# A change to a kernel

A Trainium2 kernel in Tile. Each change is traced through the code before it is run; then its result is given, and at the end why.

## The inputs

From the reference program:

~~~python
D_MODEL = 1024
BATCH = 1
SEQ = 256
DEPTH = 2
MIX_WIDTH = D_MODEL
MLA_HEADS = 8
MLA_V = (MIX_WIDTH // 2) // MLA_HEADS
MLA_NOPE = 64
MLA_ROPE = 32
MLA_Q_LORA = D_MODEL // 4
MLA_KV_LORA = D_MODEL // 8
FOX_HEADS = 8
FOX_HEAD_DIM = (MIX_WIDTH // 2) // FOX_HEADS
FOX_W = FOX_HEADS * FOX_HEAD_DIM
IN_SPLITS = (MLA_Q_LORA, MLA_KV_LORA, MLA_ROPE, FOX_W, FOX_W, FOX_W, FOX_HEADS)
IN_COLS = sum(IN_SPLITS)
Q_BLOCK = 128
ROPE_THETA = 10000.0
D_FF = D_MODEL * 7 // 2
N_EXPERTS = 8
TOP_K = 2
EPS = 1e-6
DEPTH_2 = 1
HEAD_DIM = 64
RWKV_HEADS = 8
RWKV_DIM = RWKV_HEADS * HEAD_DIM
LORA_W = 64
LORA_A = 64
LORA_G = 128
RWKV_COLS = 3 * RWKV_DIM + LORA_W + LORA_A + LORA_G
ATTN_PATTERNS = ((128, 1), (512, 4), (2048, 16))
ATTN_HEADS_PER_GROUP = 4
ATTN_HEADS = ATTN_HEADS_PER_GROUP * len(ATTN_PATTERNS)
ATTN_DIM = ATTN_HEADS * HEAD_DIM
ATTN_COLS = 3 * ATTN_DIM
ATTN_OUT_DIM = ATTN_HEADS_PER_GROUP * HEAD_DIM
ROT_DIM = HEAD_DIM // 4
ROPE_THETA_2 = 500000.0
def setup_inputs(seed=0):
    out = dict(first_inputs(seed))
    for name, value in second_inputs(seed + 1).items():
        if name != "x":
            out[name + "_2"] = value
    return out
def setup_inputs(seed=0):
    import zlib
    import numpy as np
    out = dict(_drawn_inputs(seed))
    spreads = {}
    factors = {'q_norm_g': 3.171,
     'norm1_g_2': 2.999,
     'a_gate0_2': 2.722,
     'gn_w_2': 25.458,
     'gn_b_2': 22.396,
     'q_norm_g_2': 6.99,
     'k_norm_g_2': 8.0,
     'b_merge_2': 6.474,
     'b_router_group_2': 33.715,
     'b_router_expert_2': 38.968,
     'norm2_g_2': 7.449}
    for name, (base, spread) in spreads.items():
        noise = np.random.default_rng([zlib.crc32(name.encode()), seed]).standard_normal(out[name].shape)
        drawn = base * np.exp(spread * noise) if base else spread * noise
        out[name] = jnp.asarray(drawn.astype(out[name].dtype))
    for name, factor in factors.items():
        out[name] = (out[name] * factor).astype(out[name].dtype)
    return out
~~~

## The kernel

This version passes the check below. Parts that the changes do not touch are left out, as marked.

~~~python
import itertools
import math
from contextlib import ExitStack, nullcontext
import numpy as np
import concourse.bass as bass
import concourse.tile as tile
from concourse import mybir
FT = mybir.dt.float32
FR = mybir.dt.float32r
I32 = mybir.dt.int32
AF = mybir.ActivationFunctionType
OP = mybir.AluOpType
AX = mybir.AxisListType
PSUM = bass.MemoryType.PSUM
P = 128
D = 1024
T = 256
NC = D // P
# ... lines 19 to 34 left out
def _consts():
    cols, at, n = [], {}, 0
    def put(name, a):
# ... lines 38 to 41 left out
        at[name] = (n, a.shape[1])
        n += a.shape[1]
        cols.append(a)
# ... lines 45 to 50 left out
def _consts1():
    cols, at, n = [], {}, 0
    def put(name, a):
        nonlocal n
        a = np.asarray(a, np.float32)
        at[name] = (n, a.shape[1])
        n += a.shape[1]
        cols.append(a)
# ... lines 59 to 70 left out
def _consts2():
    cols, at, n = [], {}, 0
    def put(name, a):
        nonlocal n
        a = np.asarray(a, np.float32)
        at[name] = (n, a.shape[1])
        n += a.shape[1]
        cols.append(a)
# ... lines 79 to 84 left out
def _consts4():
    cols, at, n = [], {}, 0
    def put(name, a):
        nonlocal n
        a = np.asarray(a, np.float32)
        at[name] = (n, a.shape[1])
        n += a.shape[1]
        cols.append(a)
# ... lines 93 to 108 left out
    for d in range(2):
        ms = []
        for m in (1, 2, 4, 8, 16):
            same = s32 // (2 * m) == t32 // (2 * m)
            lo, hi = (s32, t32) if d == 0 else (t32, s32)
            ms.append(same & ((lo // m) % 2 == 0) & ((hi // m) % 2 == 1))
# ... lines 115 to 118 left out
def _consts3():
    cols, at, n = [], {}, 0
    def put(name, a):
        nonlocal n
        a = np.asarray(a, np.float32)
        at[name] = (n, a.shape[1])
        n += a.shape[1]
        cols.append(a)
# ... lines 127 to 142 left out
class Ring:
# ... lines 144 to 147 left out
    def add(self, pool, slots, until=None, last=False, width=4096):
        self.sources.insert(len(self.sources) if last else 0, [pool, slots, 0, until, width])
    def plan(self, view, parts):
        self.queue.append((view, parts))
    def pump(self, limit=None):
        while self.issued < len(self.queue) and self.issued != limit:
# ... lines 154 to 162 left out
            self.live.append(view(t))
            self.held.append(src)
# ... lines 165 to 168 left out
    def free(self, n=1, at=0):
        for _ in range(n):
            self.held.pop(at)[2] -= 1
        self.pump()
class Kern:
    def __init__(self, tc, I, out, ctx):
        self.tc, self.nc, self.I, self.out, self.ctx = tc, tc.nc, I, out, ctx
        nc = self.nc
        self.const = ctx.enter_context(tc.tile_pool(name="const", bufs=1))
        self.ringp = ctx.enter_context(tc.tile_pool(name="ring", bufs=NRING))
        self.ring = Ring(nc, nc.sync)
        self.ring.add(self.ringp, NRING, width=4160)
# ... lines 181 to 200 left out
    def vector_rows(self, pool, eng, names, tag="vr"):
        rows = pool.tile([P, P], FT, name="vr", tag=tag, bufs=1)
        r, at = 0, []
        for name in names:
# ... lines 205 to 207 left out
            at.append((name, r, k, a.shape[0] if len(a.shape) > 1 else 1))
            r += k
        return rows, r, at
    def vector_cols(self, psum, rows, r, at, tag="vps"):
# ... lines 212 to 229 left out
    def start(self):
# ... lines 231 to 241 left out
        with tc.tile_pool(name="xld", bufs=2) as xp, tc.tile_pool(name="xps", bufs=2, space=PSUM) as pp:
# ... lines 243 to 255 left out
            self.load_positions(nc.sync, I["positions"], scratch)
            self.rope2 = self.c2.tile([P, 2, T], FT, tag="rope2", name="rope2")
            scratch2 = xp.tile([P, 3, T], FT, tag="rs", name="rs", bufs=2)
            self.load_positions(nc.sync, I["positions_2"], scratch2)
            self.fb = self.b1d.tile([P, 2, 8], FT, name="fb")
            nc.sync.dma_start(out=self.fb, in_=bass.AP(
                tensor=I["fox_forget_b"].tensor, offset=I["fox_forget_b"].offset, ap=[[0, P], [1, 16]]))
            self.ring.pump()
            self.vector_cols(pp, *first)
            self.ada_prep()
            for t in range(NT):
                for c0 in range(0, NC, 4):
                    ps = pp.tile([P, 4, P], FT, name="xps", tag="xps")
                    for c in range(4):
                        nc.tensor.transpose(ps[:, c], xs[t][:, (c0 + c) * P:(c0 + c + 1) * P], self.ident)
                    nc.vector.tensor_copy(self.xT[:, c0:c0 + 4, t * P:(t + 1) * P], ps)
            self.vector_cols(pp, *second)
            self.rope_table(scratch, self.c("invf1"), self.c("sgn1"), self.rope1)
            self.rope_table(scratch2, self.c("invf2"), self.c("sgn2"), self.rope2)
            self.preload(AF.Sqrt, self.rope2[:, 1])
    def stat(self, pool, ps, src, first, last, scale=1.0, tag="sq", bufs=2):
        sq = pool.tile([P, T], FT, tag=tag, name="sq", bufs=bufs)[:, :src.shape[-1]]
        self.nc.scalar.activation(sq, src, AF.Square, scale=scale)
        self.nc.tensor.matmul(ps, self.c("ones"), sq, start=first, stop=last)
    def stat_end(self, r, ps, n, eps):
        self.nc.scalar.activation(r, ps, AF.Sqrt, bias=eps, scale=1.0 / n)
        self.nc.vector.reciprocal(r, r)
    def token_stat(self, pool, sums, c, scale=1.0, tag="sq", bufs=2):
        acc, ps = sums
        sq = pool.tile([P, T], FT, tag=tag, name="sq", bufs=bufs) if c else acc
        self.nc.scalar.activation(sq, self.xT[:, c], AF.Square, scale=scale)
        one = self.c("ones")[:, 0:1]
        if c == NC - 1:
            self.token_sums(ps, acc, one, True, False)
            self.token_sums(ps, sq, one, False, True)
        elif c:
            self.nc.vector.tensor_add(acc, acc, sq)
    def token_sums(self, ps, x, w, first, last):
        for t in range(NT):
            self.nc.tensor.matmul(ps[:, t], x[:, t * P:(t + 1) * P], w, start=first and t == 0, stop=last,
                                  skip_group_check=True)
    def token_rstd(self, r, ps, n, eps):
        self.nc.scalar.activation(r, ps, AF.Sqrt, bias=eps, scale=1.0 / n)
        self.nc.vector.reciprocal(r, r)
    def spread(self, pool, ps, r, tag="ht", bufs=2):
        d = pool.tile([P, T], FT, tag=tag, name="diag", bufs=bufs)
        for t in range(NT):
            dt = d[:, t * P:(t + 1) * P]
            if t:
                self.nc.scalar.activation(dt, self.ident, AF.Copy, scale=r[:, t:t + 1])
            else:
                self.nc.vector.tensor_scalar(dt, self.ident, r[:, t:t + 1], None, op0=OP.mult)
            self.nc.tensor.matmul(ps[:, t * P:(t + 1) * P], self.c("ones"), dt, start=True, stop=True)
        return ps
    def rstd(self, pool, psum, groups, eps):
        G, vec = len(groups), self.nc.vector
        ps = psum.tile([P, G, NT, 1], FT, tag="n", name="rps", bufs=1)
        r = pool.tile([P, G, NT], FT, tag="rstd", name="rstd", bufs=2)
        for i, chunks in enumerate(groups):
            for j, ch in enumerate(chunks):
                sq = pool.tile([P, T], FT, tag="sq", name="sq", bufs=2)
                self.nc.scalar.activation(sq, ch, AF.Square)
                self.token_sums(ps[:, i], sq, self.c("ones")[:, 0:1], i == j == 0, j == len(chunks) - 1)
            self.nc.scalar.activation(r[:, i], ps[:, i, :, 0], AF.Sqrt, bias=eps, scale=1.0 / (P * len(chunks)))
        vec.reciprocal(r, r)
        ps = psum.tile([P, G, T], FT, tag="n", name="rps", bufs=1)
        return [self.spread(pool, ps[:, i], r[:, i]) for i in range(G)]
    def preload(self, func, after=None):
        if after is None:
            self.nc.scalar.activation(self.dummy, self.epst, func)
        else:
            self.nc.scalar.activation(self.dummy, after[:, 0:1], func, bias=self.epst, scale=0.0)
    def rms_mod(self, h, c, g1, shift, r):
        self.nc.vector.scalar_tensor_tensor(h[:, c], self.xT[:, c], g1[:, c:c + 1], r, op0=OP.mult, op1=OP.mult)
        self.nc.scalar.activation(h[:, c], h[:, c], AF.Identity, bias=shift[:, c:c + 1])
    def rms_mod_parts(self, *args):
        for hs in self.rms_mod_iter(*args):
            pass
        return hs
    def rms_mod_iter(self, pool, tmp, psum, g1, shift):
# ... lines 336 to 347 stand in the diff
    def split(self, hi, lo, src):
        self.nc.scalar.activation(hi, src, AF.Copy)
        self.nc.vector.tensor_tensor(lo, src, hi.bitcast(FT), op=OP.subtract)
    def split_w(self, pool, W, n0, m, bufs=4):
        K = W.shape[1]
        parts = [t[:, :K * m].rearrange("p (k m) -> p k m", k=K) for t in self.pair(pool, [P, 1024], "ws", bufs)]
        self.split(*parts, W[:, :, n0:n0 + m])
        return parts
    def product(self, ps, a, b, start, stop, **kw):
        pe = self.nc.tensor
        pe.matmul(ps, a[0], b[0], start=start, stop=False, **kw)
        pe.matmul(ps, a[0], b[1], start=False, stop=False, **kw)
        pe.matmul(ps, a[1], b[0], start=False, stop=stop, **kw)
    def shared(self, ps, i, a, b, start, stop):
        self.product(ps, a, b, start and i == 0, stop, skip_group_check=True)
    def gemm3(self, ps, w, h):
        K = w[0].shape[1]
        for k in range(K):
            self.product(ps, [x[:, k] for x in w], [x[:, k] for x in h], k == 0, k == K - 1)
    def gemm_t(self, ps, W, n0, m, h, ks=None):
        K = W.shape[1]
        for k in range(K):
            self.nc.tensor.matmul(ps, W[:, k, n0:n0 + m], h[:, k], start=(k == 0), stop=(k == K - 1))
    def ada_prep(self):
        nc = self.nc
        self.cpad = self.b1d.tile([P, NC, 32], FT, name="cpad")
        nc.vector.memset(self.cpad, 0.0)
        nc.scalar.activation(self.cpad[:, :, 0], self.vec["c"][0], AF.Silu)
        self.mod = [self.b1c.tile([P, 48], FT, name=f"mod{l}") for l in range(2)]
        self.g1 = [self.b1c.tile([P, 2, NC], FT, name=f"g1_{l}") for l in range(2)]
    def ada_step(self, *args):
        for _ in self.ada_iter(*args):
            pass
    def ada_iter(self, l, j, pool, psum, tag="g", at=0):
        nc = self.nc
# ... lines 383 to 388 stand in the diff
        self.ring.free(at=at)
        row = pool.tile([P, P], FT, tag="arow", name="arow")
        nc.scalar.activation(row, ps[:, :P], AF.Copy)
        yield
        ps2 = psum.tile([P, 512], FT, tag=tag, name="aps2")
        nc.tensor.transpose(ps2[:, :P], row, self.ident)
        self.ada_end(l, j, ps2[:, 0:P:32])
    def ada_sums(self, l, j, W, acc, k0, k1):
        vec = self.nc.vector
        for k in range(k0, k1):
            c = self.cpad[:, k, 0:1]
            if k:
                vec.scalar_tensor_tensor(acc, W[:, k], c, acc, op0=OP.mult, op1=OP.add)
            else:
                vec.tensor_scalar(acc, W[:, k], c, None, op0=OP.mult)
    def ada_sums_end(self, l, j, acc, pool, psum):
        nc = self.nc
        ps = psum.tile([P, 2, P], FT, tag="a", name="aps", bufs=1)
        for g in range(4):
            nc.tensor.matmul(ps[32 * g:32 * g + 32, 0], self.c("ones")[:, :32], acc[:, g * P:(g + 1) * P],
                             start=True, stop=True)
        row = pool.tile([P, P], FT, tag="arow", name="arow")
        nc.scalar.activation(row, ps[:, 0], AF.Copy)
        nc.tensor.transpose(ps[:, 1], row, self.ident)
        self.ada_end(l, j, ps[:, 1, 0:P:32])
    def ada_end(self, l, j, ps):
        nc = self.nc
        nc.vector.tensor_add(self.mod[l][:, 4 * j:4 * j + 4], ps, self.vec["ada_b"][l][:, 4 * j:4 * j + 4])
        for which, (sc, name) in enumerate(((1, "attn_norm_g"), (4, "ffn_norm_g"))):
            if j == 2 * sc + 1:
                nc.vector.scalar_tensor_tensor(self.g1[l][:, which], self.mod[l][:, 8 * sc:8 * sc + 8], 1.0,
                                               self.vec[name][l], op0=OP.add, op1=OP.mult)
    def load_positions(self, eng, positions, s):
        eng.dma_start(out=s[:, 0].bitcast(I32), in_=bass.AP(
            tensor=positions.tensor, offset=positions.offset, ap=[[0, P], [1, T]]))
    def rope_table(self, s, invf, sgn, out):
        nc = self.nc
        pi, ang, k = s[:, 0].bitcast(I32), s[:, 1], s[:, 2]
        nc.vector.tensor_copy(k, pi)
        nc.vector.tensor_scalar(ang, k, invf, None, op0=OP.mult)
        nc.vector.tensor_scalar(k, ang, 1.0 / TWO_PI, None, op0=OP.mult)
        nc.vector.tensor_scalar(k, k, ROUND, None, op0=OP.add)
        nc.vector.tensor_scalar(k, k, -ROUND, None, op0=OP.add)
        nc.vector.scalar_tensor_tensor(ang, k, -PI_A, ang, op0=OP.mult, op1=OP.add)
        nc.vector.scalar_tensor_tensor(ang, k, -PI_B, ang, op0=OP.mult, op1=OP.add)
        nc.vector.tensor_scalar(ang, ang, 3.1415925, -3.1415925, op0=OP.min, op1=OP.max)
        nc.scalar.activation(out[:, 1], ang, AF.Sin)
        nc.scalar.activation(k, ang, AF.Sin, scale=0.5)
        nc.vector.tensor_mul(k, k, k)
        nc.vector.tensor_scalar(out[:, 0], k, -2.0, 1.0, op0=OP.mult, op1=OP.add)
        nc.vector.tensor_scalar(out[:, 1], out[:, 1], sgn, None, op0=OP.mult)
def _spread(n, what):
    m = len(what)
    return {i: what[i * m // n] for i in range(n) if i * m // n != (i + 1) * m // n}
class Block1(Kern):
    ADA0 = 2, 3, 0, 1
    def plan_mixer(self, l, fill, second=lambda: None):
        I = self.I
        w = I["w_in"][l]
        f = lambda t: t[:, :3584].rearrange("p (c n) -> p c n", c=NC)
        self.ring.plan(f, [(lambda t: f(t)[:, :, 0:416], w[:, 0:416].rearrange("(c p) n -> p c n", p=P))])
        second()
        self.ring.plan(
            lambda t: (t[:, :1536].rearrange("p (c n) -> p c n", c=2), t[:, 1536:2560]),
            [(lambda t: t[:, :1536].rearrange("p (c n) -> p c n", c=2),
              I["w_uq"][l].rearrange("(c p) n -> p c n", p=P)),
             (lambda t: t[:, 1536:2560], I["w_ukv"][l])])
        fill(1)
        self.colblocks(w, 416, 928)
        fill(2)
        self.colblocks(w, 928, 1440)
        fill(2)
        self.colblocks(w, 1440, 1960, 520)
        fill(2)
    def out_norm(self, pool, psum, src, g):
        nc = self.nc
        r, = self.rstd(pool, psum, [[src[:, j] for j in range(4)]], self.epst)
        dst = self.pair(pool, [P, 4, T], "on")
        for j in range(4):
            o = pool.tile([P, T], FT, tag="ht", name="on", bufs=2)
            nc.vector.scalar_tensor_tensor(o, src[:, j], g[:, j:j + 1], r, op0=OP.mult, op1=OP.mult)
            self.split(dst[0][:, j], dst[1][:, j], o)
        return dst
    def mixer(self, l, WA, pool, keep, psum, fill):
        nc, ring = self.nc, self.ring
        act, vec, pool_e, pe = nc.scalar, nc.vector, nc.gpsimd, nc.tensor
        mod = self.mod[l]
        def mm(shape, name, tag="sc", bufs=2):
            return psum.tile(shape, FT, tag=tag, name=name, bufs=bufs)
        def g(shape, name):
            return psum.tile(shape, FT, tag="g", name=name)
        if l == 0:
            ps = psum.tile([P, NT, 1], FT, tag="n", name="rps", bufs=1)
            acc = keep.tile([P, T], FT, tag="sqs", name="sqs")
            for c in range(NC):
                self.token_stat(keep, (acc, ps), c)
            self.token_rstd(self.rt[:, 0], ps[:, :, 0], D, self.epst)
        pa, pb = g([P, 2, T], "pa"), g([P, 2, T], "pb")
        w = []
        def pieces(n):
            for _ in range(n):
                k = 2 * len(w)
                if k < 6:
                    w.append(self.split_w(self.wsp, WA[:, k:k + 2], 0, 448, 3))
                else:
                    w.append([pool.tile([P, 2, 512], FR, tag=t, name="ws")[:, :, :448] for t in ("vm", "vf")])
                    self.split(*w[-1], WA[:, k:k + 2, :448])
        def products(k):
            for m, ps in enumerate((pa[:, 0], pa[:, 1], pb[:, 0], pb[:64, 1])):
                self.shared(ps, m % 2, [x[:, k % 2, m * P:min(m * P + P, 448)] for x in w[k // 2]],
# ... lines 499 to 526 stand in the diff
        act.activation(c3[:, 2], pb[:, 0], AF.Copy)
        cos, sin = self.rope1[:, 0], self.rope1[:, 1]
        kr = pool.tile([P, 2, T], FT, tag="rt", name="kr")[:32]
        vec.tensor_mul(kr[:, 0], pb[0:32, 1], cos[0:32])
        vec.tensor_mul(kr[:, 1], pb[32:64, 1], sin[32:64])
        vec.tensor_add(kr[:, 0], kr[:, 0], kr[:, 1])
        k96 = pool.tile([96, 8, T], FT, tag="k96", name="k96")
        pool_e.tensor_copy(k96[64:96], kr[:, 0, None, :].to_broadcast([32, 8, T]))
        WQ, WKV = ring.get()
        wq8 = WQ.rearrange("p c (h n) -> p c h n", h=8)
        wkv8 = WKV.rearrange("p (h n) -> p h n", h=8)
        qw = pool.tile([P, 2, 1024], FT, tag="qw", name="qw")
        kw = pool.tile([P, 512], FT, tag="kw", name="kw")
        v4 = lambda k, o, n: qw[:, k, o:o + 8 * n].rearrange("p (h n) -> p h n", h=8)
        for k in range(2):
            sw = v4(k, 256, 32)
            vec.tensor_copy(v4(k, 0, 32), wq8[:, k, :, 64:96])
            vec.tensor_copy(sw[:, :, 0:16], wq8[:, k, :, 80:96])
            vec.tensor_copy(sw[:, :, 16:32], wq8[:, k, :, 64:80])
            vec.tensor_copy(v4(k, 512, 64), wq8[:, k, :, 0:64])
        vec.tensor_copy(kw.rearrange("p (h n) -> p h n", h=8), wkv8[:, :, 0:64])
        rq, rk = self.rstd(keep, psum, [[c3[:, 0], c3[:, 1]], [c3[:, 2]]], self.epst)
        for j in range(3):
            gn = self.vec["q_norm_g"][l][:, j:j + 1] if j < 2 else self.vec["kv_norm_g"][l]
            vec.scalar_tensor_tensor(c3[:, j], c3[:, j], gn, rq if j < 2 else rk, op0=OP.mult, op1=OP.mult)
        q96 = pool.tile([96, 8, T], FT, tag="q96", name="q96")
        for gr in range(2):
            rt = pool.tile([P, 2, T], FT, tag="rt", name="rt")
            px = mm([P, 2, T], "px")
            for i in range(2):
                for k in range(2):
                    o = 256 * i + P * gr
                    pe.matmul(px[:, i], qw[:, k, o:o + P], c3[:, k], start=(k == 0), stop=(k == 1))
            vec.tensor_mul(rt[:, 0], px[:, 0], cos)
            vec.tensor_mul(rt[:, 1], px[:, 1], sin)
            for j in range(4):
                b = slice(32 * j, 32 * j + 32)
                vec.tensor_add(q96[64:96, 4 * gr + j], rt[b, 0], rt[b, 1])
        for hp in range(4):
            pn = mm([P, 2, T], "pn")
            for k in range(2):
                pe.matmul(pn[:, 0], qw[:, k, 512 + P * hp:512 + P * hp + P], c3[:, k], start=(k == 0), stop=(k == 1))
            pe.matmul(pn[:, 1], kw[:, P * hp:P * hp + P], c3[:, 2], start=True, stop=True)
            for j in range(2):
                act.activation(q96[0:64, 2 * hp + j], pn[64 * j:64 * j + 64, 0], AF.Copy)
                vec.tensor_copy(k96[0:64, 2 * hp + j], pn[64 * j:64 * j + 64, 1])
        vm = pool.tile([P, NT, 512], FT, tag="vm", name="vm")
        for t in range(NT):
            pv = mm([P, 512], "pv")
            pe.matmul(pv, c3[:, 2, t * P:(t + 1) * P], wkv8[:, :, 64:128], start=True, stop=True)
            act.activation(vm[:, t], pv, AF.Copy)
        ring.free()
        fill(1)
        cm = self.c("causal")
        parts = ((0, P, 0, P), (P, 384, P, T))
        def attend(score, V, scale, name, between=lambda: None):
            oT = pool.tile([P, 4, T], FT, tag="oT", name="oT")
            for hp in range(4):
                s = pool.tile([P, 2, 384], FT, tag="s", name="s", bufs=3)
                mx = pool.tile([P, 4, 2, 2], FT, tag="mx", name="mx", bufs=4)
                for j in range(2):
                    ps = mm([P, 512], "sc")
                    for i, (o0, o1, q0, k1) in enumerate(parts):
                        score(ps, 2 * hp + j, o0, o1, q0, k1)
                        vec.tensor_tensor_reduce(s[:, j, o0:o1], ps[:, o0:o1], cm[:, T - k1:], 1.0, NEG,
                                                 op0=OP.add, op1=OP.max, accum_out=mx[:, 0, j, i:i + 1])
                vec.tensor_scalar(mx[:, 1], mx[:, 0], -scale, None, op0=OP.mult)
                for j in range(2):
                    for i, (o0, o1, q0, k1) in enumerate(parts):
                        act.activation(s[:, j, o0:o1], s[:, j, o0:o1], AF.Exp, bias=mx[:, 1, j, i:i + 1], scale=scale,
                                       accum_out=mx[:, 2, j, i:i + 1])
                vec.reciprocal(mx[:, 3], mx[:, 2])
                po = mm([P, 512], "po", "po", 1)
                for j in range(2):
                    hh, b = 2 * hp + j, 64 * j
                    for i, (o0, o1, q0, k1) in enumerate(parts):
                        vec.tensor_scalar(s[:, j, o0:o1], s[:, j, o0:o1], mx[:, 3, j, i:i + 1], None, op0=OP.mult)
                    pt = mm([P, 512], "pt", "pt")
                    for q in range(3):
                        pe.transpose(pt[:, q * P:(q + 1) * P], s[:, j, q * P:(q + 1) * P], self.ident)
# ... lines 607 to 614 left out
            return self.out_norm(keep, psum, oT, self.vec[name][l])
# ... lines 616 to 625 left out
        for dst in (qf, kf):
            W = ring.get()
# ... lines 628 to 634 left out
        W = ring.get()
# ... lines 636 to 642 left out
        pv = [g([P, 512], "fv") for _ in range(NT)]
# ... lines 644 to 658 left out
        act.activation(z[:, 1], z[:, 1], AF.Ln, bias=1.0)
        vec.scalar_tensor_tensor(z[:, 2], z[:, 0], 0.0, z[:, 1], op0=OP.min, op1=OP.subtract)
# ... lines 661 to 664 left out
        f8 = keep.tile([P, T], FT, tag="ht", name="f8", bufs=2)[:8]
# ... lines 666 to 670 left out
        on = attend(fox, vf, 0.125, "fox_out_g", lambda: self.mixer_out(l, on, keep, psum))
        return on
    def mixer_end(self, l, on, pool, psum):
        ps = psum.tile([P, NT, 1], FT, tag="n", name="rps", bufs=1)
        lg = None
        if l:
            vec, sh = self.nc.vector, [P, NC, 8]
            w = pool.tile([P, 2, NC, 8], FT, tag="sq", name="rwg", bufs=2)
            vec.tensor_tensor(w[:, 0], self.rw1, self.g1[l][:, 1, :, None].to_broadcast(sh), op=OP.mult)
# ... lines 680 to 686 left out
        self.mixer_out(l, on, pool, psum, (pool.tile([P, T], FT, tag="sqs", name="sqs"), ps), lg)
# ... lines 688 to 692 left out
    def residual(self, ps, c, g, tok=slice(0, T)):
        x = self.xT[:, c, tok]
        self.nc.vector.scalar_tensor_tensor(x, ps, g[:, c:c + 1], x, op0=OP.mult, op1=OP.add)
    def mixer_out(self, l, on, pool, psum, sums=None, lg=None):
        def stats(c):
            if lg is not None:
                self.token_sums(lg[0], self.xT[:, c], lg[1][:, c], c == 0, c == NC - 1)
            self.token_stat(pool, sums, c)
        W = self.ring.get()
# ... lines 702 to 723 left out
    def ffn(self, l, hs, psum, pool):
        nc, pe = self.nc, self.nc.tensor
        def ada(i):
            if i not in self.ADA:
                yield
                yield
                return
            W = self.ring.get()
            acc = pool.tile([P, 512], FT, tag="acc", name="acc")
            self.ada_sums(*self.ADA[i], W, acc, 0, 4)
            yield
# ... lines 735 to 737 left out
            yield
        hid = self.pair(pool, [P, 28, T], "hid")
        turns = itertools.count()
        def parts(W, n0, m):
            own = next(turns) % 4 == 3
            return self.split_w(pool if own else self.wsp, W, n0, m, 1 if own else 3)
        for n in range(14):
            W = self.ring.get()
            more = ada(n)
            pgs = [psum.tile([P, 2, T], FT, tag="g", name="pg") for _ in range(2)]
# ... lines 748 to 756 left out
            for m in range(2):
# ... lines 758 to 767 left out
                next(more)
# ... lines 769 to 771 left out
        for n in range(7):
            W = self.ring.get()
# ... lines 774 to 779 left out
            for i in range(4):
# ... lines 781 to 791 left out
                if i % 2:
                    next(more)
        self.token_rstd(self.rt[:, 0], sums[1][:, :, 0], D, self.epst)
    def plan_block1(self):
        I = self.I
        def ada(l, j, end=12):
            js = iter(range(j, end))
            def fill(n):
                for _, j in zip(range(n), js):
# ... lines 801 to 806 left out
        for j in self.ADA0[:3]:
# ... lines 808 to 812 left out
        self.plan_mixer(0, ada(0, 4, self.DONE), lambda: ada0(self.ADA0[3]))
# ... lines 814 to 817 left out
    def block1_dense(self, ring1=lambda: None):
        with self.tc.tile_pool(name="b1w", bufs=1) as self.wsp:
            self.dense(ring1)
    def dense(self, ring1):
        tc = self.tc
        def ada(l, j, pool, psum, end=12, tag="g"):
            js = iter(range(j, end))
            def fill(n):
                for _, j in zip(range(n), js):
                    self.ada_step(l, j, pool, psum, tag)
            return fill
        def mix(l):
            with tc.tile_pool(name="b1", bufs=1) as keep, tc.tile_pool(name="ps1", bufs=2, space=PSUM) as psum:
                with tc.tile_pool(name="b1a", bufs=1) as pool:
                    if l == 0:
                        for j in self.ADA0[:3]:
                            self.ada_step(0, j, pool, psum)
                    WA = self.ring.get()
                    on = self.mixer(l, WA, pool, keep, psum, (lambda n: None) if l else ada(0, 4, pool, psum, self.DONE))
                if l:
                    ring1()
                self.mixer_end(l, on, keep, psum)
# ... lines 840 to 842 left out
        with tc.tile_pool(name="b1f", bufs=1) as pool, tc.tile_pool(name="ps1f", bufs=2, space=PSUM) as psum:
            hs = self.rms_mod_parts(pool, pool, psum, self.g1[0][:, 1], self.mod[0][:, 24:32])
            self.ffn(0, hs, psum, pool)
        mix(1)
class Moe(Block1):
# ... lines 848 to 886 left out
    def slots(self, pool, psum, oh, E, between=lambda: None):
# ... lines 888 to 910 left out
    def token_major(self, pool, psum, h):
        nc = self.nc
        ht = pool.tile([P, NT, D], FT, name="htok")
        for c0 in range(0, NC, 4):
            for t in range(NT):
# ... lines 916 to 918 left out
                nc.scalar.copy(ht[:, t, c0 * P:(c0 + 4) * P], ps)
            yield ht
# ... lines 921 to 927 left out
    def moe1(self):
        tc, ring = self.tc, self.ring
        nc, pe, vec, act = self.nc, self.nc.tensor, self.nc.vector, self.nc.scalar
        E, CAP = 8, CAP1
        with ExitStack() as ctx:
            keep = ctx.enter_context(tc.tile_pool(name="m1k", bufs=1))
# ... lines 934 to 942 left out
            parts, todo, slot = [], iter(work), [None]
            def ahead():
                for e, s, n, k in todo:
                    if k == 0:
                        slot[0] = ring.get()
                    parts.append(self.split_w(keep, slot[0][:, k:k + 2], 0, 512, 3) if s < 2 else
                                 self.split_w(keep, slot[0][:, k:k + 1], 0, D, 3))
# ... lines 950 to 952 left out
            with tc.tile_pool(name="m1r", bufs=1) as rp:
                r = self.spread(rp, psum.tile([P, 512], FT, tag="gu", name="rps")[:, :T], self.rt[:, 0])
                h = rp.tile([P, NC, T], FT, tag="h", name="h")
                chunks = iter(range(NC))
                def between():
                    for c in chunks:
                        self.rms_mod(h, c, self.g1[1][:, 1], self.mod[1][:, 24:32], r)
                        return
                oh, m = self.top2(keep, self.lg1, E, between)
                for _ in chunks:
                    assert False
                TM = self.token_major(keep, psum, h)
                next(TM)
                sel, pos = self.slots(keep, psum, oh, E, ahead)
                ht = next(TM)
# ... lines 968 to 974 left out
            def gather(e, c0):
# ... lines 976 to 978 left out
                for c in range(4):
                    for t in range(NT):
                        pe.matmul(ps[:, c], ht[:, t, (c0 + c) * P:(c0 + c + 1) * P], GT[0][:, t],
                                  start=(t == 0), stop=(t == NT - 1))
                self.split(xs[0][:, c0:c0 + 4], xs[1][:, c0:c0 + 4], ps)
            def scatter_table(e):
# ... lines 985 to 993 left out
                late.append((2, transposes))
# ... lines 995 to 1005 left out
            G = self.gates(keep, oh, m, E)
            over = self.most(keep, psum, sel, E)
            for e, s, n, k in work:
                if s < 2 and k == 0:
                    if s == 0:
                        gu = []
                    gu.append(psum.tile([P, 512], FT, tag="gu", name="gu"))
                if s == 2 and n == k == 0:
                    acc = [psum.tile([P, 512], FT, tag="acc", name="acc", bufs=2) for _ in range(2)]
# ... lines 1015 to 1027 left out
                if s == 1 and k == 6:
# ... lines 1029 to 1038 left out
                    late.append((1, transposes))
# ... lines 1040 to 1072 left out
            self.overflow(over, E, CAP, 28, ht, pos, sel, G, self.I["moe_w_gate"][0], self.I["moe_w_up"][0],
                          self.I["moe_w_down"][0], add, again)
    def overflow(self, over, E, cap, nf, ht, pos, sel, G, wg, wu, wd, add, end=None, scale=None):
# ... lines 1076 to 1079 left out
        with tc.If(most > cap):
            with tc.tile_pool(name="ov", bufs=1) as pool, tc.tile_pool(name="ovp", bufs=4, space=PSUM) as psum, \
                    tc.tile_pool(name="ovd", bufs=1, space=bass.MemoryType.DRAM) as dpool:
# ... lines 1083 to 1087 left out
                with tc.For_i(0, E) as e:
# ... lines 1089 to 1092 left out
                    for r in range(passes):
# ... lines 1094 to 1103 left out
                        for c in range(NC):
                            ps = psum.tile([P, 512], FT, tag="f", name="fx")
                            for t in range(NT):
                                pe.matmul(ps[:, :P], ht[:, t, c * P:(c + 1) * P], oh[:, t],
# ... lines 1108 to 1116 left out
                        xs.append(x)
                        gs.append(g)
                        ys.append(y)
                    with tc.For_i(0, nf) as f:
# ... lines 1121 to 1127 left out
                        for r in range(passes):
                            ps = [psum.tile([P, 512], FT, tag="f", name="fh") for _ in range(2)]
# ... lines 1130 to 1144 left out
        return psum.tile([P, NT, 2], FT, tag=tag, name="nps", bufs=bufs)
    def norm_stats(self, pool, sums, c0, **kw):
        for c in range(c0, c0 + 2):
            sq = pool.tile([P, T], FT, name="sq", **kw)
            self.nc.scalar.activation(sq, self.xT[:, c], AF.Square)
            self.token_sums(sums, sq, self.gg[:, c], c == 0, c == NC - 1)
    def norms(self, sums):
# ... lines 1152 to 1157 left out
        act.activation(r, a, AF.Sqrt, bias=self.epst, scale=1.0 / D)
        vec.reciprocal(self.rt, self.rt)
class Block2(Moe):
# ... lines 1161 to 1166 left out
        r, at = 0, {}
# ... lines 1168 to 1183 left out
        cols, rows, r, at = self.vec2
# ... lines 1185 to 1236 left out
    def hsum(self, psum, src, n, name, tag):
        out = []
        for j in range(0, n, 2):
# ... lines 1240 to 1242 left out
            out.append(ps)
# ... lines 1244 to 1249 left out
    def hspread(self, psum, rows, n, name, tag):
        out = []
        for j in range(0, n, 2):
# ... lines 1253 to 1256 left out
            out.append(ps)
        return out
    def rwkv(self, hs, pool, tmp, pg, psum, late):
# ... lines 1260 to 1262 left out
        def tl(shape, tag, bufs=1):
# ... lines 1264 to 1266 left out
        def shifted(W, m, dst, ci):
            ps = pg.tile([P, 512], FT, tag="g", name="sh")
            self.gemm3(ps[:, :T], self.split_w(tmp, W, m * P, P, 2), hs)
# ... lines 1270 to 1274 left out
        W = ring.get()
        xx = tmp.tile([P, 2, T], FT, tag="xx", name="xx")
# ... lines 1277 to 1279 left out
        w0, w1 = (tl([P, 4096], "w", 2) for _ in range(2))
# ... lines 1281 to 1285 left out
        for i, dst in enumerate((r, k, v)):
            W = ring.get()
# ... lines 1288 to 1291 left out
        xw = tmp.tile([64, T], FT, tag="xw", name="xw")
# ... lines 1293 to 1299 left out
        for d in range(2):
            for m in range(4):
                ps = psum.tile([P, 512], FT, tag="n", name="ag")
                pe.matmul(ps[:, :T], UP[64:128, d, m * P:(m + 1) * P], xx[64:128, 0], start=True, stop=True)
                act.activation(a[:, d, m], ps[:, :T], AF.Sigmoid, bias=V["a_gate0_2"][:, 4 * d + m:4 * d + m + 1])
# ... lines 1305 to 1313 left out
        t1 = tmp.tile([P, 4, T], FT, tag="t1", name="t1")
# ... lines 1315 to 1338 left out
        yield
        pool, psum, early, after = late
# ... lines 1341 to 1350 left out
        def te(shape, tag, bufs=1):
            return early.tile(shape, FT, tag=tag, name=tag, bufs=bufs)
        def prep(d, ch, n):
# ... lines 1354 to 1360 left out
            E = te([P, 3, 4, 64], "E")
# ... lines 1362 to 1507 left out
        for n in range(8):
            if n + AHEAD < 8:
                ahead.append(prep(*jobs[n + AHEAD], n + AHEAD))
# ... lines 1511 to 1519 left out
        act.activation(rn, self.hrows(psum, t1, 4, "va", "c"), AF.Sqrt, bias=self.gneps[0:32], scale=1.0 / 64)
# ... lines 1521 to 1528 left out
    def dilated(self, hs, pool, pg, psum):
# ... lines 1530 to 1534 left out
        def tl(shape, tag, bufs=1):
            return pool.tile(shape, FT, tag=tag, name=tag, bufs=bufs)
        qk = []
        for which, gname in (("q", "q_norm_g_2"), ("k", "k_norm_g_2")):
            x = tl([P, 6, T], "aq" + which)
            sq = tl([P, 6, T], "asq")
            for b in range(2):
                W = ring.get()
                first = which == "q" and b == 0
                if first:
                    pq = [pg.tile([P, 2, T], FT, tag="g", name="qp") for _ in range(2)]
# ... lines 1546 to 1561 left out
            act.activation(rn, self.hrows(psum, sq, 6, "an", "n"), AF.Sqrt, bias=self.epst[0:32], scale=1.0 / 64)
# ... lines 1563 to 1573 left out
            qk.append(x)
            yield
        q, k = qk
        v = tl([P, NT, 768], "av")
        for b in range(2):
            W = ring.get()
            pv = [pg.tile([P, 512], FT, tag="g", name="vp") for _ in range(NT)]
# ... lines 1581 to 1589 left out
        yield
# ... lines 1591 to 1593 left out
        for i in (0, 2, 1, 3):
# ... lines 1595 to 1598 left out
                ps = psum.tile([P, NT, T], FT, tag="at", bufs=4, name="as")
# ... lines 1600 to 1611 left out
            for t in range(NT):
                act.activation(s[:, t], s[:, t], AF.Exp, bias=st[:, 0, i, t:t + 1], scale=0.125,
# ... lines 1614 to 1616 left out
            for g in range(3):
                ps = psum.tile([P, 2, T], FT, tag="at", bufs=4, name="apt")
# ... lines 1619 to 1621 left out
                pT.append(tl([P, 2, T], "apT", 3))
                (act.copy if g % 2 else vec.tensor_copy)(pT[g], ps)
            po = psum.tile([P, NT, 64], FT, tag="at", bufs=4, name="apo")
# ... lines 1625 to 1633 left out
            yield
        ps = psum.tile([P, 2, T], FT, tag="at", bufs=4, name="aot")
# ... lines 1636 to 1639 left out
    def merge_gates(self, psum, sg, b0, b1, product):
        nc, ring = self.nc, self.ring
        for b in range(b0, b1):
            W = ring.get()
            for m in range(4):
# ... lines 1645 to 1647 left out
                nc.scalar.activation(sg[:, c], ps, AF.Tanh, bias=self.bm[:, c:c + 1], scale=0.5)
            ring.free()
    def merge(self, psum, pool, rw, sg, psum2):
        nc, vec, ring = self.nc, self.nc.vector, self.ring
        where = itertools.cycle("vk")
        def parts(W, k0, n0, m):
            w = rw.tile([P, 2, 4, m], FR, tag=next(where), name="ws")
# ... lines 1655 to 1663 left out
        ring.free(at=2)
        hi = pool.tile([P, NC, T], FR, tag="h", name="mg")
        for c in range(0, NC, 2):
# ... lines 1667 to 1672 left out
            nc.scalar.activation(hi[:, c:c + 2], m, AF.Copy, scale=0.5)
        ring.free(at=2)
        lo = [x.tile([P, 4, T], FR, tag=t, name="mg1") for x, t in ((rw, "g"), (pool, "yr"))]
        for c in range(0, NC, 2):
            vec.scalar_tensor_tensor(lo[c // 4][:, c % 4:c % 4 + 2], sg[:, c:c + 2], 0.5, hi[:, c:c + 2].bitcast(FT),
                                     op0=OP.mult, op1=OP.subtract)
        r = self.spread(pool, psum2.tile([P, 512], FT, name="r1")[:, :T], self.rt[:, 0], "ya", 1)
        for c in range(NC):
            vec.scalar_tensor_tensor(self.xT[:, c], self.xT[:, c], self.fg[:, 0, c:c + 1], r, op0=OP.mult, op1=OP.mult)
        self.preload(AF.Sqrt, hi[:, NC - 1].bitcast(FT))
        sums = pool.tile([P, T], FT, tag="c2", name="sqs"), psum2.tile([P, NT, 1], FT, name="rps")
        lg = psum2.tile([P, NT, 36], FT, name="pl")
        def stats(c):
            self.token_sums(lg, self.xT[:, c], self.rw2[:, c], c == 0, c == NC - 1)
            self.token_stat(pool, sums, c, tag="ya", bufs=1)
        for n, W in enumerate(WO):
            for m in range(4):
                c = 4 * n + m
                ps = psum.tile([P, 512], FT, tag="g", name="w2")
                for k in range(NC):
                    if k % 4 == 0:
                        w = parts(W, k, m * P, P)
                    self.product(ps[:, :T], (w[:, 0, k % 4], w[:, 1, k % 4]), (hi[:, k], lo[k // 4][:, k % 4]),
                                 k == 0, k == NC - 1)
                vec.tensor_add(self.xT[:, c], self.xT[:, c], ps[:, :T])
# ... lines 1698 to 1705 left out
    def block2_mix(self, right, left):
        tc = self.tc
        rw = self.rw = left.enter_context(tc.tile_pool(name="rw", bufs=1))
        with ExitStack() as ctx:
# ... lines 1710 to 1715 left out
            B = ctx.enter_context(ExitStack())
# ... lines 1717 to 1719 left out
            with ExitStack() as A:
                pa = A.enter_context(tc.tile_pool(name="b2pa", bufs=2, space=PSUM))
                da = A.enter_context(tc.tile_pool(name="da", bufs=1))
                h = self.b2.tile([P, NC, T], FT, tag="h", name="h")
                hs = self.pair(da, [P, NC, T], "hs")
                with tc.manual_schedule():
                    r = self.spread(da, pg.tile([P, 512], FT, tag="g", name="rps")[:, :T], self.rt[:, 1], "diag", 1)
                    for c in range(NC + 1):
                        if c < NC:
                            self.nc.vector.scalar_tensor_tensor(h[:, c], self.xT[:, c], self.fg[:, 1, c:c + 1],
# ... lines 1730 to 1734 left out
                for _ in self.dilated(hs, da, pg, pa):
                    pass
                R = self.rwkv(hs, rw, da, pg, pa, late)
                next(R)
                self.merge_gates(pg, sg, 0, GATES, lambda ps, W, n: self.gemm3(
                    ps, self.split_w(da, W, n, P, 2), hs))
            late.append(B.enter_context(tc.tile_pool(name="rwj", bufs=1)))
            late.append(B.enter_context(tc.tile_pool(name="b2pd", bufs=2, space=PSUM)))
            E = B.enter_context(ExitStack())
            late.append(E.enter_context(tc.tile_pool(name="rwe", bufs=1)))
            self.ringz = right.enter_context(ExitStack())
            def slots(n):
                self.ring.add(self.ringz.enter_context(tc.tile_pool(name="ringz", bufs=n, side="right")), n)
# ... lines 1748 to 1752 left out
            late.append(after)
# ... lines 1754 to 1757 left out
            for _ in R:
                pass
# ... lines 1760 to 1786 left out
    def moe2(self):
        tc, ring = self.tc, self.ring
        nc, pe, vec, act = self.nc, self.nc.tensor, self.nc.vector, self.nc.scalar
        E, CAP, NQ = 32, CAP2, 8
        with ExitStack() as ctx:
            keep = ctx.enter_context(tc.tile_pool(name="m2k", bufs=1))
# ... lines 1793 to 1795 left out
            self.xtok = self.xT.rearrange("p c t -> p (c t)").rearrange("p (t d) -> p t d", t=NT)
            ht = keep.tile([P, NT, D], FT, name="htok")
            rows = []
            for t in range(NT):
                for c0 in range(0, NC, 4):
                    ps = psum.tile([P, 512], FT, tag="acc" if t else "gu2", name="htp", bufs=2)
                    for c in range(4):
                        pe.transpose(ps[:, c * P:(c + 1) * P], self.xT[:, c0 + c, t * P:(t + 1) * P], self.ident)
                    act.activation(ht[:, t, c0 * P:(c0 + 4) * P], ps, AF.Copy, scale=self.rt[:, 0, t:t + 1])
                    rows.append((self.xtok[:, t, c0 * P:(c0 + 4) * P], ps))
# ... lines 1806 to 1810 left out
            m = keep.tile([P, NT], FT, name="gm")
            w = keep.tile([P, NT, 4], FT, name="gw4")
            og = keep.tile([P, NT, 4], FT, name="og")
            ix = keep.tile([P, NT], FT, name="gi")
# ... lines 1815 to 1821 left out
            le = keep.tile([P, NT, 4, 8], FT, name="le")
            vec.tensor_tensor(le, lg[:, :, 4:36].rearrange("p t (g e) -> p t g e", g=4),
                              og[:, :, :, None].to_broadcast([P, NT, 4, 8]), op=OP.add)
            oh, mm = self.top2(keep, le.rearrange("p t g e -> p t (g e)"), E)
            sel, pos = self.slots(keep, psum, oh, E)
# ... lines 1827 to 1838 left out
            def gather(x, GT, c0, n=4):
                ps = psum.tile([P, n, P], FT, tag="gu", name="xps")
                for c in range(n):
                    for t in range(NT):
                        pe.matmul(ps[:, c], ht[:, t, (c0 + c) * P:(c0 + c + 1) * P], GT[:, t],
# ... lines 1844 to 1873 left out
            for q in range(NQ):
                ps = [psum.tile([P, 512], FT, tag="gu2", name="gu2", bufs=2) for _ in range(2)]
                for s in range(2):
                    for k in range(0, NC, 2):
                        if q == s == 0 and k < 6:
                            gather(x, GT, k + 2, 2)
                        W = ring.get()
# ... lines 1881 to 1885 left out
                    if s == 0 and q == 0:
                        vec.tensor_tensor(w, lg4, m[:, :, None].to_broadcast([P, NT, 4]), op=OP.subtract)
                        act.activation(w, w, AF.Exp)
                        gp = keep.tile([P, NT], FT, name="gp")
                        vec.tensor_reduce(gp, w, axis=AX.X, op=OP.add)
                        vec.reciprocal(gp, gp)
                        G = self.gates(keep, oh, mm, E, scale=gp)
                        over = self.most(keep, psum, sel, E)
# ... lines 1894 to 1909 left out
                acc = [psum.tile([P, 512], FT, tag="acc", name="acc", bufs=2) for _ in range(2)]
# ... lines 1911 to 1915 left out
                if q + 1 < NQ:
                    for f in range(4):
                        W = ring.get()
# ... lines 1919 to 1928 left out
                else:
                    for o in range(2):
                        for f in range(0, 4, 2):
                            W = ring.get()
# ... lines 1933 to 1947 left out
            self.overflow(over, E, CAP, 4, ht, pos, sel, G, self.I["w_gate_2"][0], self.I["w_up_2"][0],
                          self.I["w_down_2"][0], add, lambda *_: [write(o) for o in range(2)], scale=g2)
def program(tc, I, out):
    with ExitStack() as ctx:
        K = Block2(tc, I, out, ctx)
        K.plan_block1()
        n0 = len(K.ring.queue)
        K.plan_moe1()
        n1 = len(K.ring.queue)
        K.plan_b2()
        K.plan_b2b()
        K.plan_b2c()
        K.plan_moe2()
        K.xT = K.const.tile([P, NC, T], FT, name="xT")
        with ExitStack() as C2:
            K.c2 = C2.enter_context(tc.tile_pool(name="c2", bufs=1, side="right"))
            with tc.tile_pool(name="b1c", bufs=1) as K.b1c:
                with ExitStack() as X:
                    K.ring.add(X.enter_context(tc.tile_pool(name="ringx", bufs=2, side="right")), 2, n1, True, 4160)
                    def ring1():
                        K.ring.add(X.enter_context(tc.tile_pool(name="ringy", bufs=3, side="right")), 3, n1)
                        K.ring.pump()
                    with tc.tile_pool(name="b1d", bufs=1) as K.b1d:
                        K.start()
                        K.block1_dense(ring1)
                    with tc.manual_schedule():
                        K.moe1()
            K.ring.sources = [s for s in K.ring.sources if s[3] is None]
            with ExitStack() as L2:
                K.block2_mix(C2, L2)
                with tc.manual_schedule():
                    K.moe2()
# ... lines 1980 to 1987 left out
def kernel(**inputs):
# ... lines 1989 to 2001 left out
    for i, (shape, dtype) in enumerate(_OUTS):
        dt = _mybir.dt.from_np(_np.dtype(dtype))
        outs.append(nc.dram_tensor(f"out_{i}_dram", shape, dt, kind="ExternalOutput").ap())
# ... lines 2005 to 2008 left out
~~~

## The check

Each version is built for the chip and then run in the instruction-level simulator with its race detector on. The run must end, and the outputs must be finite and agree with the reference within bounds. A version can fail by a data race, a semaphore race, a deadlock, NaN or inf, wrong values, a read of memory that it has not written, or a refusal by the build. The simulator fills memory that was never written with NaN and refuses most reads of bytes that still belong to an earlier tile. Tile gives a tile its slot at its first write; tiles of one tag take their slots in the order in which the code first writes them, while other ready work may be reordered; a deadlock over slots is found when the kernel is built.

## Change 1, to the kernel above

~~~diff
--- before.py
+++ after.py
@@ -336,12 +336,16 @@
         nc = self.nc
         r = self.spread(tmp, psum.tile([P, 512], FT, tag="n", name="rps", bufs=1)[:, :T], self.rt[:, 0])
         hi, lo = self.pair(pool, [P, NC, T], "hs")
-        for c in range(NC):
-            t = tmp.tile([P, T], FT, tag="ht", name="ht", bufs=2)
-            nc.vector.scalar_tensor_tensor(t, self.xT[:, c], g1[:, c:c + 1], r, op0=OP.mult, op1=OP.mult)
-            nc.scalar.activation(hi[:, c], t, AF.Identity, bias=shift[:, c:c + 1])
-            nc.vector.scalar_tensor_tensor(lo[:, c], t, shift[:, c:c + 1], hi[:, c].bitcast(FT),
-                                           op0=OP.add, op1=OP.subtract)
+        ts = []
+        for c in range(NC + 1):
+            if c < NC:
+                ts.append(tmp.tile([P, T], FT, tag="ht", name="ht", bufs=2))
+                nc.vector.scalar_tensor_tensor(ts[c], self.xT[:, c], g1[:, c:c + 1], r, op0=OP.mult, op1=OP.mult)
+                nc.scalar.activation(hi[:, c], ts[c], AF.Identity, bias=shift[:, c:c + 1])
+            if c:
+                b = c - 1
+                nc.vector.scalar_tensor_tensor(lo[:, b], ts[b], shift[:, b:c], hi[:, b].bitcast(FT),
+                                               op0=OP.add, op1=OP.subtract)
             yield hi, lo
     def pair(self, pool, shape, tag, bufs=1):
         return [pool.tile(shape, FR, tag=tag + x, name=tag + x, bufs=bufs) for x in "hl"]
@@ -383,6 +387,8 @@
         W = self.ring.get()
         ps = psum.tile([P, 512], FT, tag=tag, name="aps")
         for k in range(NC):
+            if k == NC // 2:
+                yield
             for g in range(4):
                 nc.tensor.matmul(ps[32 * g:32 * g + 32, :P], self.cpad[:, k], W[:, k, g * P:(g + 1) * P],
                                  start=(k == 0), stop=(k == NC - 1))
@@ -499,28 +505,31 @@
                             [x[:, k] for x in hs], k == 0, k == NC - 1)
         with self.tc.manual_schedule() if l == 0 else nullcontext():
             H = self.rms_mod_iter(pool, keep, psum, self.g1[l][:, 0], mod[:, 0:8])
-            for _ in range(4):
+            A = self.ada_iter(0, self.ADA0[3], keep, psum, "sc", at=1) if l == 0 else iter(())
+            K = iter(range(NC))
+            def some(n, f, it):
+                for _, k in zip(range(n), it):
+                    f(k)
+            for _ in range(5):
                 hs = next(H)
             vec.tensor_copy(WA[:, :, 416:432], WA[:, :, 400:416])
             vec.tensor_copy(WA[:, :, 432:448], WA[:, :, 384:400])
-            pieces(2)
-            if l == 0:
-                A = self.ada_iter(0, self.ADA0[3], keep, psum, "sc", at=1)
-                next(A)
-            for k in range(1):
-                products(k)
-            for _ in A if l == 0 else ():
+            next(A, None)
+            pieces(1)
+            some(1, products, K)
+            next(A, None)
+            pieces(1)
+            some(1, products, K)
+            for _ in A:
                 pass
-            for _ in range(2):
-                next(H)
+            next(H)
+            next(H)
             pieces(1)
-            for k in range(1, 4):
-                products(k)
-            for _ in range(2):
-                next(H)
+            some(2, products, K)
+            for _ in H:
+                pass
             pieces(1)
-            for k in range(4, NC):
-                products(k)
+            some(NC, products, K)
         ring.free()
         c3 = pool.tile([P, 3, T], FT, tag="c3", name="c3")
         act.activation(c3[:, 0:2], pa, AF.Copy)
~~~

### Trace

**1. Hunks in order.**
- Hunk 1, `rms_mod_iter`: loop of NC + 1 = 9 trips; `lo[:, b]` trails `hi[:, c]` by one trip. Touches tag "ht" (2 slots), "hs" pairs, `shift`, `g1`, `r`; 9 yields instead of 8.
- Hunk 2, `ada_iter`: a new `yield` at k == 4, inside the accumulation into `aps`.
- Hunk 3, `mixer`: `A` is created earlier, and is an empty iterator for l = 1; `K` and `some` hand out product indices; the first `next(H)` loop runs 5 times instead of 4; `pieces`, `products` and the ada parts are interleaved anew.

**2. "ht" slots over the nine trips.** Does the lag need a third slot? `spread` first takes one "ht" tile for `diag`, read by its two matmuls. Trip 0 writes ts[0] in the other slot. Trip 1 writes ts[1], which waits for those diag matmuls, already issued, and then issues the `lo[:, 0]` read of ts[0]. Trip 2 writes ts[2] in the slot of ts[0], whose last reader was issued in trip 1. Trip 4: ts[4] replaces ts[2], whose last reader `lo[:, 2]` came in trip 3. Trip 7: ts[7] replaces ts[5], read last in trip 6. Trip 8 writes no ts and issues `lo[:, 7]` with ts[7] and `shift[:, 7:8]`. Every release precedes the write that needs it, so two slots are enough.

**3. Index of the shift.** `shift[:, b:c]` with b = c - 1 is one column, [P, 1], the same column that `hi[:, b]` took as bias. The operands are SBUF tensors and a per-partition scalar, on VectorE, as in the removed form. The shapes agree.

**4. `rms_mod_parts`.** It drains the generator with `for hs in ...: pass`, so nine yields instead of eight do not matter; trip 8 completes `lo[:, 7]` before the return.

**5. The new yield in `ada_iter`.** Can products land inside the open group in `aps` and clear its written bits? The Trainium skill's PSUM page says that a `first_mm` matmul clears bits over the bank and the quadrants written. `aps` is a [P, 512] fp32 tile, a whole 2 KiB bank, under tag "sc". `products` writes `pa` and `pb` under tag "g", in other tiles and so other banks. Inside `aps` each g writes its own 32-partition quadrant with start at k = 0 only. The split after k = 3 therefore leaves the four open groups intact. `ada_step` drains the generator, so its extra yield is harmless.

**6. Ring order.** On the first `next(A, None)`, `self.ring.get()` takes the W for `ADA0[3]`, after WA, as before. No `ring.get` stands between that and the second `next`, which reaches `self.ring.free(at=at)` with at = 1 while WA is held at 0. The third drain runs the transpose and `ada_end`. For l = 1, `iter(())` with default None does nothing.

**7. Product indices.** Does `zip(range(n), it)` lose an element of K? The range is asked first, so it ends before `it` is drawn. The calls give k = 0; then 1; then 2 and 3; then 4 to 7. `pieces` gives w[0], w[1], w[2] from `wsp` (3 slots) and w[3] from "vm"/"vf". products(0) and products(1) use w[0]; 2 and 3 use w[1], made before; 4 to 7 use w[2] and w[3], both made before. At products(2), `hs` holds lo up to 5; before products(4) the `for _ in H` loop finishes lo 6 and 7. All product operands exist in time.

**8. Who writes `shift` before `hi` reads it?** In the mixer the call is `self.rms_mod_iter(pool, keep, psum, self.g1[l][:, 0], mod[:, 0:8])`, so shift column c is column c of `self.mod[l]`. For l = 0, `mod` is filled by `ada_end`: `self.mod[l][:, 4 * j:4 * j + 4]`. `ADA0 = 2, 3, 0, 1`. `dense` runs `for j in self.ADA0[:3]: self.ada_step(0, j, pool, psum)`, hence j = 2, 3, 0, which writes columns 8–11, 12–15 and 0–3. Columns 4–7 belong to j = 1, which is `ADA0[3]`, the generator `A`. `fill` is `ada(0, 4, ...)`, which starts at j = 4 and does not supply them either.

**9. The fifth trip against A.** The first loop is now `for _ in range(5): hs = next(H)`, which runs c = 0, 1, 2, 3, 4. Trips 0 to 3 read columns 0–3, written. Trip 4 issues `nc.scalar.activation(hi[:, c], ts[c], AF.Identity, bias=shift[:, c:c + 1])` with `mod[:, 4:5]`. At that point `A` has not even been started: the first `next(A, None)` follows the two WA copies, and `ada_end` for j = 1 is only reached in `for _ in A: pass`, after products(1). The old code made only four calls to `next(H)` before A was drained.

**10. Are columns 4–7 initialised elsewhere?** `ada_prep` creates `self.b1c.tile([P, 48], FT, name=f"mod{l}")` and memsets only `cpad`. No printed line writes columns 4–7 earlier. Could Tile move the read behind the later write? The read is traced first, so the dependency is write-after-read: `ada_end` waits for the activation, not the reverse; l = 0 is moreover under `manual_schedule`. The bias operand is thus a column never written, on every schedule.

**11. Consequence.** If the simulator let the read pass, NaN fill would go into `hi[:, 4]`. The `lo[:, 4]` trip, c = 5, comes after A and would use the proper shift, but subtracts that `hi`; products(4) would carry the NaN into `pa` and `pb`. For l = 1 `iter(())` leaves no such gap, since `mod[1]` is not built by A.

**12. Weighing.** Slots, PSUM groups, ring order and product indices close. The certain fault, and the first met, is the ScalarE bias read of `mod0` column 4 ahead of `ada_end(0, 1, ...)`. The forecast is a read of never-written memory; the same event seen through its fill value would be NaN, the nearest alternative.

Verdict before the run: it reads memory that it has not written, or goes out of bounds (chance of passing: 3 in 100).

### Result

The version read memory that it had not written, or went out of bounds.

~~~text
RuntimeError: Attempt to read data for sbuf tensor mod0_132 (id: 30) accessed memory that's uninitialized
~~~

## Trying a fix

Step 9 found it: mod0_132 in the message is `mod0`, whose column 4 the fifth `next(H)` reads as bias before `ada_end` for j = 1 writes columns 4 to 7. The repair has to keep the bias read of trip 4 behind the drained `A`; restoring the count of four does so.

~~~diff
--- before.py
+++ after.py
@@ -511,5 +511,5 @@
                 for _, k in zip(range(n), it):
                     f(k)
-            for _ in range(5):
+            for _ in range(4):
                 hs = next(H)
             vec.tensor_copy(WA[:, :, 416:432], WA[:, :, 400:416])
~~~

Before `A` ends, trips 0 to 3 read only columns 0 to 3 and finish `lo` 0 to 2, enough for products 0 and 1. The next two trips finish `lo` 3 and 4 before products 2 and 3; draining `H` runs trips 6 to 8 before products 4 to 7. No tile or slot is added. The risk left is a fault in left-out lines that the first one hid. Chance of passing: 92 in 100.

The patched version passed the check.

The pass confirms that four trips before `A` is drained cure the fault: trip 4 now reads its bias after `ada_end`. The split of `ada_iter` and the new order of `products` stay. Given up is the early fifth trip, so `lo[:, 3]`, which needs nothing from `A`, also waits until after it. The hunks were tested only together, and the patched version was not run on a chip.

## Why change 1 failed

The rule is that a value must be written before it is read. It is part of the check. What protected the bias before the change was the call count: four calls of `next(H)` ahead of the drained `A`, and the other four after it.

On a chip the bias would presumably be whatever bytes the slot held (inferred, not run). `lo[:, 4]` later subtracts the same `hi`, so finite leftovers would partly cancel; how badly the result suffers is not settled.

The trace in hindsight. Steps 8 to 10 decided it, and they hold.

The failing run bears out step 10, which drew from printed lines only that nothing initialised the column earlier. It also settles the alternative of step 11: the read is refused before any NaN can spread. Step 10's claim for every schedule rests on the traced order of read and later write.

The patched version keeps the lagging loop, the split of `ada_iter` and the order of `products`, so its pass supports steps 2 to 7 in the simulator only, apart from step 7's count for five early calls: with four, `lo` is finished up to 4 at products(2), not up to 5. It also shows that the fifth early call was not needed: `products(0)` and `products(1)` use `lo` 0 and 1, which four trips supply.

To carry over. When a generator is advanced further ahead of a producer, list for each call what it reads and compare that with what has been written by that point. A loop that lags one output by a trip needs one more call only where a consumer uses the lagged output by then, and that call, unless it is the last trip, also issues the next trip's reads.
